# Two-stage network: convolution and attention mixers, then modulated attention and FFN layers

A Trainium2 kernel in Tile, and a series of changes to it. Each change is traced through the code, then its result is given.

The kernel runs two mixer layers with FFNs on 256 columns, then two layers of FFN, attention and FFN on 512 columns (256 for the queries of the last attention and for the last FFN), all kept in `xres`. Weights stream through `Stream`: a DMA fills one of three `wraw` slots, ScalarE writes the high part and VectorE the low part into five `wh`/`wl` slots, and `get`/`done` count tiles in and out. `mm3` forms each product from three matmuls on these parts and leaves out low times low. In attention, `tick` pipelines `scores`, `soft`, `trans` and `av` per unit, while the generator `products` fills TensorE with the query and output projections between them. PSUM is four `mm` and four `ax` banks, and the generated semaphores and slot releases order all engines.

## The inputs

The reference program's inputs, by name, type and shape:

~~~text
x: float32 [1, 256, 1024]
norm_mix_g: float32 [2, 1024]
w_in: float32 [2, 1024, 2832]
conv_w: float32 [2, 31, 256]
conv_b: float32 [2, 256]
conv_ln_g: float32 [2, 256]
conv_ln_b: float32 [2, 256]
moba_out_g: float32 [2, 256]
gla_gate_w: float32 [2, 16, 256]
gla_gate_b: float32 [2, 256]
gla_out_g: float32 [2, 512]
w_out: float32 [2, 1024, 1024]
norm_ffn_g: float32 [2, 1024]
ffn_w_up: float32 [2, 1024, 5632]
ffn_conv_w: float32 [2, 3, 5632]
ffn_conv_b: float32 [2, 5632]
ffn_w_down: float32 [2, 2816, 1024]
final_g: float32 [1024]
c_2: float32 [1, 1024]
ctx_2: float32 [1, 256, 1024]
c_ctx_2: float32 [1024]
w_ada_2: float32 [2, 1024, 9216]
b_ada_2: float32 [2, 9216]
norm_g_2: float32 [2, 3, 1024]
w_ffn_up_2: float32 [2, 2, 1024, 5632]
w_ffn_down_2: float32 [2, 2, 2816, 1024]
w_in_2: float32 [2, 1024, 2304]
w_out_2: float32 [2, 1024, 1024]
qk_norm_g_2: float32 [2, 4, 64]
na_rpb_2: float32 [2, 8, 15, 31]
wa_sink_2: float32 [2, 8]
~~~

## The kernel

This version passes the check below. Parts that the changes do not touch are left out, as marked.

~~~python
import math
from contextlib import ExitStack
import numpy as np
import concourse.bass as bass
import concourse.tile as tile
from concourse import mybir
from concourse._compat import with_exitstack
F32 = mybir.dt.float32
F32R = mybir.dt.float32r
BF16 = mybir.dt.bfloat16
I32 = mybir.dt.int32
AF = mybir.ActivationFunctionType
OP = mybir.AluOpType
AX = mybir.AxisListType
PSUM = bass.MemoryType.PSUM
DEPTH = 2
D = 1024
KT = 8
T1 = 256
T2 = 512
DFF = 2816
NFT = DFF // 128
MASKED = -(2.0 ** 100)
EPS = 1e-6
LN_EPS = 1e-5
def _offsets(sizes):
    cols, off = {}, 0
    for n, k in sizes:
        cols[n] = (off, k)
        off += k
    return cols, off
PV1, NPV1 = _offsets([(f"{n}{l}", k) for l in range(DEPTH) for n, k in (
    ("gmix", 8), ("gffn", 8), ("lng", 2), ("mobag", 2), ("glag", 4))] + [] +
    [(f"{n}{l}", k) for l in range(DEPTH) for n, k in (
        ("cw", 62), ("cb", 2), ("lnb", 2), ("fcw", 132), ("fcb", 44))])
NG1 = PV1["cw0"][0]
PV2, NPV2 = _offsets([(f"{n}{l}", k) for l in range(DEPTH) for n, k in (("ng", 24), ("qkg", 4))] + [("gfin", 8)] +
                     [(f"{n}{l}", k) for l in range(DEPTH) for n, k in (("bada", 72), ("sink", 8))])
NG2 = PV2["bada0"][0]
CA, NCA = _offsets([("o256", 128), ("o128", 128), ("bt", 128), ("suf", 128), ("cmask", 4)])
C32, NC32 = _offsets([("o1024", 128), ("ident", 128), ("blk64", 128), ("perm", 128), ("cos", 256), ("sin", 256)])
CB, NCB = _offsets([("ident", 128), ("causal", 128), ("wa0", 256), ("wa1", 256)])
NQ = 2
DOWN1 = [(0, 0), (0, 1), (1, 0), (1, 1), (0, 2), (1, 2)] + [(d, i) for d in range(2, 8) for i in range(3)]
FILL = ((2, 1, 1, 2, 1, 1), (2, 2, 2, 2))
XW = 640
X0 = 304
A0 = 48
SHIFT = 112
OFF_H = 16
OFF_V = 48
ORDER = {"start": "DAS", "mix0": "A", "ffn0": "DA", "mix1": "A", "ffn1": "DA", "f00": "DA", "at0": "", "f01": "A", "f10": "DA",
         "at1": "", "f11": ""}
class Stream:
    def __init__(self, nc, raw, split, items, rb, hb):
        self.nc, self.raw, self.split, self.items = nc, raw, split, items
        self.rb, self.hb = rb, hb
        self.di = self.si = self.gi = self.ndone = 0
        self.raws, self.parts, self.lows = {}, {}, []
    def late(self):
        while self.lows:
            lo, r, h, n = self.lows.pop(0)
            self.nc.vector.tensor_tensor(lo, r[:, :n], h, op=OP.subtract)
    def fetch(self, most=99):
        most += self.di
        while self.di < most and self.di < len(self.items) and self.di < self.si + self.rb - len(self.lows):
            src, n, _ = self.items[self.di]
            r = self.raw.tile([128, 1024], F32, name="wraw", tag="wraw", bufs=self.rb)
            self.nc.sync.dma_start(r[:, :n], src)
            self.raws[self.di] = r
            self.di += 1
    def pump(self, most=2):
        nc = self.nc
        self.late()
        room = self.si + most
        while True:
            self.fetch()
            if self.si in self.raws and self.si < min(room, self.ndone + self.hb):
                _, n, o = self.items[self.si]
                r = self.raws.pop(self.si)
                h = self.split.tile([128, 1024], F32R, name="wh", tag="wh", bufs=self.hb)
                lo = self.split.tile([128, 1024], F32R, name="wl", tag="wl", bufs=self.hb)
                h, lo = h[:, o:o + n], lo[:, o:o + n]
                nc.scalar.activation(h, r[:, :n], AF.Copy)
                self.lows.append((lo, r, h, n))
                self.parts[self.si] = (h, lo)
                self.si += 1
                if len(self.lows) == self.rb:
                    self.late()
                continue
            break
    def get(self, width):
        while self.gi >= self.si:
            self.pump()
        if self.gi >= self.si - len(self.lows):
            self.late()
        h, lo = self.parts.pop(self.gi)
        self.gi += 1
        return (h.rearrange("p (k f) -> p k f", f=width), lo.rearrange("p (k f) -> p k f", f=width))
    def done(self, n=1):
        self.ndone += n
        self.pump()
@with_exitstack
def body(ctx: ExitStack, tc: tile.TileContext, A, out, stop=None):
    nc = tc.nc
    V, S, PE, G = nc.vector, nc.scalar, nc.tensor, nc.gpsimd
# ... lines 107 to 115 left out
    def table(name):
        ins = S.preload_act_table_set(name)
        if ORDER[at[0]]:
            tc.keep_in_program_order(ins)
    order("start")
    cp = ctx.enter_context(tc.tile_pool(name="cp", bufs=1))
    wk = ctx.enter_context(tc.tile_pool(name="wk", bufs=2))
    raw = ctx.enter_context(tc.tile_pool(name="raw", bufs=1))
    spl = ctx.enter_context(tc.tile_pool(name="spl", bufs=1))
    ps = ctx.enter_context(tc.tile_pool(name="ps", bufs=1, space=PSUM))
    pools = {}
    def mm_bank():
        return ps.tile([128, 512], F32, name="mm", tag="mm", bufs=4)
    def ax_bank():
        return ps.tile([128, 512], F32, name="ax", tag="ax", bufs=4)
    items = []
    def whole(ap, n=1024):
        for i in range(ap.shape[0]):
            items.append((ap[i], n, 0))
    def down_items(ap, cuts, split):
        for d in range(8):
            k0 = 0
            for n in cuts:
                items.append((ap[d, :, k0 * 128:(k0 + n) * 128], n * 128, OFF_H if split and d >= 6 else 0))
                k0 += n
    for l in range(DEPTH):
        whole(A["w1in"][l])
        whole(A["w1out"][l])
        whole(A["w1up"][l])
        for d, i in DOWN1:
            items.append((A["w1dn"][l][d, :, i * 1024:min(i * 1024 + 1024, NFT * 128)], min(1024, NFT * 128 - i * 1024), 0))
    for l in range(DEPTH):
        for j in range(2):
            if j == 1:
                whole(A["w2k"][l])
                for half in range(2):
                    k0 = 0
                    for n in (3, 3, 2):
                        items.append((A["w2v"][l, half, :, k0 * 320:(k0 + n) * 320], n * 320, OFF_V))
                        k0 += n
                    whole(A["w2q"][l][NQ:] if half else A["w2q"][l][:NQ])
                whole(A["w2out"][l])
            for half in range(2):
                whole(A["w2up"][l, j, half])
                down_items(A["w2dn"][l, j, half], (6, 5), half == 1 and (l, j) != (DEPTH - 1, 1))
    RB, HB = 3, 5
    TAPS = 4
    st = Stream(nc, raw, spl, items, rb=RB, hb=HB)
    pv1s = cp.tile([128, NG1], F32, name="pv1s")
    S.dma_start(pv1s, A["pv1"][:, :NG1])
    table("natural_log_exp_and_others")
    xres = cp.tile([128, KT, T2], F32, name="xres")
    for k in range(0, KT, 2):
        nc.sync.dma_start(xres[:, k:k + 2, T1:], A["xT"][:, k:k + 2, :])
        if k == 0:
            st.fetch(1)
    st.fetch()
    xh = cp.tile([128, KT, XW], F32R, name="xh")
    xl = cp.tile([128, KT, XW], F32R, name="xl")
    cp.tile([128, 32], F32, name="gap")
    c32 = cp.tile([128, NC32], F32, name="c32")
    pv2 = cp.tile([128, NPV2], F32, name="pv2")
    cb = cp.tile([128, NCB], BF16, name="cbf")
    epst = cp.tile([128, 2], F32, name="epst")
    V.memset(epst[:, 0:1], EPS)
    V.memset(epst[:, 1:2], LN_EPS)
    def P(name, i=0, n=1):
        if name in PV2:
            return pv2[:, PV2[name][0] + i:PV2[name][0] + i + n]
        o = PV1[name][0] + i
        return pv1s[:, o:o + n] if o < NG1 else pv1[:, o - NG1:o - NG1 + n]
    def K(name):
        t, (o, k) = (c32, C32[name]) if name in C32 else (ca, CA[name])
        return t[:, o:o + k]
    def KB(name):
        o, k = CB[name]
        return cb[:, o:o + k]
    mods = [cp.tile([128, 2, 72], F32, name=f"mods{l}") for l in range(DEPTH)]
    gains = [cp.tile([128, 2, 3, 8], F32, name=f"gains{l}") for l in range(DEPTH)]
    gates = [cp.tile([128, 2, 3, 8], F32, name=f"gates{l}") for l in range(DEPTH)]
    class Conds:
        def __init__(self, pool, l, t0, n, steps):
            self.l, self.t, self.end, self.n, self.steps = l, t0, t0 + n, 2 * n, steps
            self.pool, self.todo, self.raws = pool, 0, []
            self.c = pool.tile([128, 2, D], F32, name="cbc")
            self.junk = pool.tile([128, D], BF16, name="junk")
# ... lines 202 to 205 left out
        def load(self):
            while len(self.raws) < 4 and self.t < self.end:
                r = self.pool.tile([128, D], F32, name="craw", tag="craw", bufs=2)
# ... lines 209 to 218 left out
        def step(self):
            self.todo += self.n
            while self.todo >= self.steps and self.raws:
                self.todo -= self.steps
                self.one()
        def finish(self):
            while self.raws:
                self.one()
# ... lines 227 to 232 left out
    def gate_end(l, j):
        for c in range(2):
            m = mods[l][:, c, 24 * j:24 * j + 24]
            V.tensor_tensor(m[:, 16:24], m[:, 16:24], P(f"bada{l}", 24 * j + 16, 8), op=OP.add)
            V.tensor_scalar(gates[l][:, c, j, :], m[:, 16:24], 0.5 if j != 1 else 1.0, None, op0=OP.mult)
    def cond_end(l, j):
        gain_end(l, j)
        gate_end(l, j)
    tables = ["natural_log_exp_and_others"]
    def lnexp():
        if tables[0] is None:
            tables[0] = "natural_log_exp_and_others"
            table(tables[0])
    def other():
        tables[0] = None
    def mm3(o, wh, wl, xh, xl, start, stop):
        PE.matmul(o, wh, xh, start=start, stop=False)
        PE.matmul(o, wh, xl, start=False, stop=False)
        PE.matmul(o, wl, xh, start=False, stop=stop)
    def rs_act(v, t, eps=0):
        w = pools["wk"].tile([128, pools["w"]], F32, name="w", tag="rw", bufs=2)
        lnexp()
        S.activation(w[:, :t], v, AF.Ln, bias=epst[:, eps:eps + 1])
        r = pools["wk"].tile([128, pools["w"]], F32, name="r", tag="r0", bufs=2)
# ... lines 257 to 259 left out
    def rs_dve(v, t, w, r, eps=0):
        V.scalar_tensor_tensor(w[:, :t], v, EPS if eps == 0 else LN_EPS, w[:, :t], op0=OP.add, op1=OP.mult)
        V.scalar_tensor_tensor(r[:, :t], w[:, :t], -3.0, r[:, :t], op0=OP.add, op1=OP.mult)
        return r
    def rs(v, t, eps=0):
        return rs_dve(v, t, *rs_act(v, t, eps), eps)
    def sq_tile():
        return pools["wk"].tile([128, pools["w"]], F32, name="sq", tag="sq", bufs=3 if pools["w"] == 256 else 2)
    def split2(h, lo, src):
        S.activation(h, src, AF.Copy)
        V.tensor_tensor(lo, src, h, op=OP.subtract)
    def new_acc(i=0):
        return wk.tile([128, 256], F32, name="acc", tag=f"acc{i}", bufs=1)
    def tmp():
        if pools["w"] == 256:
            return p1.tile([128, 256], F32, name="y", tag="u", bufs=4)
        return p2.tile([128, 512], F32, name="y2", tag="t2", bufs=3)
    def gemm_f(n, xh, xl, lo, hi, at=None):
        banks = []
        for i in range(0, n, 2):
# ... lines 280 to 291 left out
    HALF = ((1, 0, T1), (0, T1, T2))
    accs = [None, None]
    waiting = []
    def sq_res(h, d):
        _, a, b = HALF[h]
        if d == 0:
            accs[h] = new_acc(h)
            S.activation(accs[h], xres[:, d, a:b], AF.Square)
            return
        q = sq_tile()[:, :256]
        S.activation(q, xres[:, d, a:b], AF.Square)
        waiting.append((h, q))
        while len(waiting) > (0 if d == 7 else 1):
            i, q = waiting.pop(0)
            V.tensor_tensor(accs[i], accs[i], q, op=OP.add)
    def add_res2(h, d, bank, l, j, lo):
        c, a, b = HALF[h]
        V.scalar_tensor_tensor(xres[:, d, a:b], bank[:, a - lo:b - lo], gates[l][:, c, j, d:d + 1], xres[:, d, a:b],
                               op0=OP.mult, op1=OP.add)
# ... lines 311 to 335 left out
    def gain_x(d):
        g = gains[DEPTH - 1][:, 0, 2, d:d + 1]
        a = slice(A0, A0 + T1)
        S.activation(xh[:, d, a], xres[:, d, T1:], AF.Copy, scale=g)
        V.scalar_tensor_tensor(xl[:, d, a], xres[:, d, T1:], g, xh[:, d, a], op0=OP.mult, op1=OP.subtract)
    def norm_half(h, l, j):
        for _ in norm_steps(h, l, j):
            pass
    with ExitStack() as c1:
        p1 = c1.enter_context(tc.tile_pool(name="p1", bufs=1))
        pools["wk"], pools["w"] = p1, 256
        xin = xres[:, :, T1:]
        zero = p1.tile([128, 128], BF16, name="zero")
        V.memset(zero, 0.0)
        pv1 = p1.tile([128, NPV1 - NG1], F32, name="pv1")
        ca = p1.tile([128, NCA], F32, name="ca")
        gmask = p1.tile([128, 128], I32, name="gmask")
        n0 = C32["o1024"][0]
        G.dma_start(c32[:, n0:n0 + 128], A["c32"][:, n0:n0 + 128])
        def operand(k, gname, final=False):
            nonlocal acc, acc2
            x = xin[:, k, :]
# ... lines 358 to 378 left out
        def add_res(d, bank, gname):
            V.tensor_tensor(xin[:, d, :], bank[:, :T1], xin[:, d, :], op=OP.add)
            operand(d, gname, gname is None)
        def first_pair():
            rt = p1.tile([128, T1], F32, name="rn", tag="rn", bufs=1)
            held = {}
            def mean():
                held["v"] = ax_bank()
                PE.matmul(held["v"][:, :T1], K("o1024"), acc, start=True, stop=True)
                held["s"] = rs_act(held["v"][:, :T1], T1)
# ... lines 389 to 397 left out
        def warm(n):
            b = ax_bank()
            for _ in range(n):
                PE.matmul(b[:, :128], zero, zero, start=True, stop=True)
        def first_tiles():
            nonlocal acc
            warm(50)
            for k in range(KT):
                S.activation(xh[:, k, X0:X0 + T1], xin[:, k, :], AF.Copy, scale=P("gmix0", k))
                V.scalar_tensor_tensor(xl[:, k, X0:X0 + T1], xin[:, k, :], P("gmix0", k), xh[:, k, X0:X0 + T1],
                                       op0=OP.mult, op1=OP.subtract)
                if k == 1:
                    st.pump(1)
                    st.late()
            st.pump(1)
            st.late()
            banks = []
            for i in range(4):
                wh, wl = st.get(128)
                b = mm_bank()[:, :T1]
                for k in range(KT):
                    PE.matmul(b, wh[:, k, :], xh[:, k, X0:X0 + T1], start=(k == 0), stop=False)
                    PE.matmul(b, wh[:, k, :], xl[:, k, X0:X0 + T1], start=False, stop=False)
                for k in range(KT):
                    PE.matmul(b, wl[:, k, :], xh[:, k, X0:X0 + T1], start=False, stop=(k == KT - 1))
                banks.append(b)
                if i < 3:
                    st.pump(1)
                    st.late()
                if i == 0:
                    acc = new_acc(1)
                    S.activation(acc, xin[:, 0, :], AF.Square)
                    for k in range(1, KT):
                        q = sq_tile()[:, :T1]
                        S.activation(q, xin[:, k, :], AF.Square)
                        V.tensor_tensor(acc, acc, q, op=OP.add)
                    nc.sync.dma_start(pv1, A["pv1"][:, NG1:])
                    nc.sync.dma_start(c32[:, n0 + 128:], A["c32"][:, n0 + 128:])
                    nc.sync.dma_start(ca, A["ca"])
                    nc.sync.dma_start(pv2, A["pv2"])
                    nc.sync.dma_start(gmask, A["gmask"])
                    nc.sync.dma_start(cb, A["cbf"])
                if i == 2:
                    v = ax_bank()[:, :T1]
                    PE.matmul(v, K("o1024"), acc, start=True, stop=True)
                    rt = p1.tile([128, T1], F32, name="rn", tag="rn", bufs=1)
                    w, r = rs_act(v, T1)
                    V.scalar_tensor_tensor(w[:, :T1], v, EPS, w[:, :T1], op0=OP.add, op1=OP.mult)
                    V.scalar_tensor_tensor(rt, w[:, :T1], -3.0, r[:, :T1], op0=OP.add, op1=OP.mult)
            return rt, banks
        def mixer(mp, l):
            gw = mp.tile([17, 256], F32, name="gw")
            nc.sync.dma_start(gw, A["gate"][l])
            pg = mp.tile([32, T1], F32, name="pg")
            G.memset(pg, 1.0)
            at = mp.tile([128, 4, 2, 128], F32, name="at")
            G.memset(at, 0.0)
            hc = mp.tile([128, 2, 30 + T1], F32, name="hc")
            G.memset(hc[:, :, 0:30], 0.0)
            def glu(ct, bv, bg):
                sg = p1.tile([128, T1], F32, name="sg", tag="y", bufs=3)
                V.tensor_tensor(sg, bg[:, :T1], rt, op=OP.mult)
                V.tensor_tensor(hc[:, ct, 30:30 + T1], bv[:, :T1], rt, op=OP.mult)
                if ct == 0:
                    table("sigmoid_and_others")
                    other()
                S.activation(sg, sg, AF.Sigmoid)
                if l == 0:
                    st.done(2)
                V.tensor_tensor(hc[:, ct, 30:30 + T1], hc[:, ct, 30:30 + T1], sg, op=OP.mult)
            if l == 0:
                rt, banks = first_tiles()
# ... lines 470 to 472 left out
            else:
                rt, banks = first_pair()
                st.done(2)
                banks += gemm_f(2, xh, xl, X0, X0 + T1)
                glu(0, *banks[:2])
                st.done(2)
                glu(1, *banks[2:])
            rc_ps = ax_bank()
            for tt in range(2):
                PE.matmul(rc_ps[:, tt:tt + 1], rt[:, tt * 128:tt * 128 + 128], K("ident")[:, 0:1], start=True, stop=True)
            rc = mp.tile([128, 2], F32, name="rc")
# ... lines 484 to 488 left out
            acv = mp.tile([128, 2, T1], F32, name="acv")
# ... lines 490 to 499 left out
            def ftile(ev, n=TAPS):
# ... lines 501 to 503 left out
                conv(n)
            def vtiles(n, parts, width, dst, hooks):
                banks = [mm_bank() for _ in range(2)]
                k = 0
# ... lines 508 to 524 left out
            def pair(tag):
                return mp.tile([128, 512], F32, name=tag, tag=tag)
            def two(t):
                return t.rearrange("p (a b) -> p a b", a=2)
            qs, ks = pair("qs"), pair("ks")
            def evac(dst, f=1.0):
                return lambda b: V.scalar_tensor_tensor(dst, b[:, :T1], f, rt, op0=OP.mult, op1=OP.mult)
# ... lines 532 to 582 left out
            def parts(tt):
                kdm[tt] = mp.tile([128, 4, 256], F32, name="kdm", tag="kdm")
                for cc in range(4 if tt == 0 else 3):
                    S.activation(kdm[tt][:, cc, :], two(kd)[:, tt, :], AF.Copy, scale=K("cmask")[:, cc:cc + 1])
# ... lines 587 to 597 left out
            MQ = ((0, 128), (128, 384))
            def m_soft(h):
                s_ps = pst[h]
                nm = wk.tile([128, 2], F32, name="nm", tag="nm", bufs=4)
                sm = wk.tile([128, 2], F32, name="sm", tag="sm", bufs=4)
                p = mp.tile([128, 384], F32, name="p", tag="mp", bufs=2)
# ... lines 604 to 614 left out
            def m_trans(h):
# ... lines 616 to 619 left out
                pst[h] = mp.tile([128, 384], F32, name="pt", tag="mpt", bufs=2)
                S.activation(pst[h], t_ps[:, 0:384], AF.Copy)
            mo = {}
            def m_av(j):
# ... lines 624 to 632 left out
                om = p1.tile([128, T1], F32, name="om", tag="u", bufs=4)
# ... lines 634 to 637 left out
            mp.tile([128, 56], F32, name="gapy")
            yh = mp.tile([128, KT, T1], F32R, name="yh")
            yl = mp.tile([128, KT, T1], F32R, name="yl")
# ... lines 641 to 645 left out
            def m_norm(j):
                om, v, (w, r) = mo[j]
                r = rs_dve(v[:, :T1], T1, w, r)
                y = p1.tile([128, T1], F32, name="y", tag="y", bufs=3)
# ... lines 650 to 656 left out
            vs = mp.tile([128, 2, 512], F32, name="vs")
            sta = mp.tile([128, 2, 8, 128], F32, name="sta")
# ... lines 659 to 706 left out
            def g_sq(par):
                s4 = wk.tile([128, 4], F32, name="s4", tag="s4", bufs=2)
# ... lines 709 to 713 left out
                w4 = wk.tile([128, 4], F32, name="w4", tag="w4", bufs=2)
                r4 = wk.tile([128, 4], F32, name="r4", tag="r4", bufs=2)
# ... lines 716 to 726 left out
            def g_trans(par):
                gps[par] = ax_bank()
                for i in range(4):
                    PE.transpose(gps[par][:, i * 128:i * 128 + 128], on[par][:, i * 128:i * 128 + 128], K("ident"))
            sr = mp.tile([128, 4, T1], F32, name="sr", tag="kdm")
            def g_out(par):
                for dt in range(2):
                    h = 2 * dt + par
                    y = p1.tile([128, T1], F32, name="y", tag="y", bufs=3)
# ... lines 736 to 738 left out
            def rtile(j):
                ftile(evac(sr[:, j, :]))
# ... lines 741 to 777 left out
            for ct in range(2):
                y = p1.tile([128, T1], F32, name="y", tag="y", bufs=3)
# ... lines 780 to 799 left out
        for l in range(DEPTH):
            if l:
                order("mix1")
            with tc.tile_pool(name=f"mp{l}", bufs=1) as mp:
# ... lines 804 to 808 left out
            with ExitStack() as cf:
                fp = cf.enter_context(tc.tile_pool(name=f"fp{l}", bufs=1))
                hids = []
                us, flight = {}, []
                def stages(t, bank):
                    f, w = t // 2, lambda j: P(f"fcw{l}", 3 * t + j)
                    u0 = p1.tile([128, T1], F32, name="u0", tag="y", bufs=3)
                    u = us[t] = fp.tile([128, T1], F32, name="u", tag="uf", bufs=5)
# ... lines 817 to 830 left out
                    hh = fp.tile([128, T1], F32R, name="hh", tag=f"hh{f}")
                    hl = fp.tile([128, T1], F32R, name="hl", tag=f"hl{f}")
# ... lines 833 to 890 left out
    p2 = ctx.enter_context(tc.tile_pool(name="p2", bufs=1))
    pools["wk"], pools["w"] = p2, 512
    def both_norms(acc, acc2):
# ... lines 894 to 902 left out
        gain = wk.tile([128, 8], F32, name="gg", tag="gg", bufs=1)
# ... lines 904 to 912 left out
    def first_group(n, lo, l, j):
# ... lines 914 to 916 left out
        for h in range(2):
# ... lines 918 to 920 left out
            for i in range(0, n, 2):
                while len(ch) < min(n, i + 2):
                    ch.append(st.get(128))
                for k in range(KT):
                    if (h, i, k) == at:
                        first_norm() if (l, j) == (0, 0) else norm_half(1, l, j)
                    for bk, (wh, wl) in zip(banks[i:i + 2], ch[i:i + 2]):
                        mm3(bk[:, a - lo:b - lo], wh[:, k, :], wl[:, k, :], xh[:, k, a:b], xl[:, k, a:b],
                            k == 0, k == KT - 1)
        return banks
    def down(d0, parts, rhs, l, j, lo, sq, hook, step=lambda: None):
        nk = sum(parts)
        hs = [h for h in range(2) if HALF[h][1] >= lo]
        end = sq is None
        split = sq and len(hs) == 2
        def fin(h, d, b):
            add_res2(h, d, b, l, j, lo)
            if (l, j) == (DEPTH - 1, 1):
                gain_x(d)
            if sq:
                sq_res(h, d)
            if end:
                nc.sync.dma_start(out[:, d, :], xres[:, d, T1:])
        for d in range(d0, 6 if split else 8):
            b = mm_bank()
            k = 0
            for _ in parts:
                wh, wl = st.get(128)
                for kk in range(wh.shape[1]):
                    rh, rl = rhs(k, lo, T2)
                    mm3(b[:, :T2 - lo], wh[:, kk, :], wl[:, kk, :], rh, rl, k == 0, k == nk - 1)
                    k += 1
                if k < nk:
                    st.done()
                    step()
            for h in hs:
                fin(h, d, b)
            st.done()
            step()
        if not split:
            for _ in hook():
                pass
            return
        ch = {d: [st.get(128) for _ in parts] for d in (6, 7)}
        banks = {d: mm_bank() for d in (6, 7)}
        g = iter(())
        def go(n):
            for _ in range(n):
                next(g, None)
        for h in range(2):
            _, a, c = HALF[h]
            for d in (6, 7):
                k = 0
                for wh, wl in ch[d]:
                    for kk in range(wh.shape[1]):
                        if (h, d, k) == (0, 6, nk // 2):
                            st.pump()
                        if (h, d, k) == (1, 6, nk // 2):
                            st.pump()
                            g = hook()
                            go(2)
                        rh, rl = rhs(k, a, c)
                        mm3(banks[d][:, a - lo:c - lo], wh[:, kk, :], wl[:, kk, :], rh, rl, k == 0, k == nk - 1)
                        k += 1
                    if h == 1 and k < nk:
                        st.done()
                fin(h, d, banks[d])
                if h == 1:
                    go(1 if d == 6 else 2)
                    st.done()
                    if d == 6:
                        go(2)
        for _ in g:
            pass
        st.late()
    NH = NFT // 2
    def ffn2(fp, l, j, lo, hook):
        t = T2 - lo
        end = (l, j) == (DEPTH - 1, 1)
        conds = None
        lo1, hi1 = (lo + SHIFT, T2 + SHIFT) if end else (lo, T2)
        h0 = A0 if end else 0
        def deferred(n):
            banks = [mm_bank() for _ in range(n)]
            for i in range(0, n, 2):
                ch = [st.get(128) for _ in range(2)]
# ... lines 1007 to 1016 left out
        def deferred_out(bg, bu, r):
            g, u = (fp.tile([128, T1], F32, name=n, tag=n, bufs=2) for n in ("dg", "du"))
            bias = wk.tile([128, 2], F32, name="nm", tag="nm", bufs=4)
# ... lines 1020 to 1027 left out
        def pair_out(bg, bu):
            g = p2.tile([128, 512], F32, name="g2", tag="t2", bufs=3)
# ... lines 1030 to 1033 left out
        def split_g(g):
            hh = fp.tile([128, 512], F32R, name="hh2", tag="hh2", bufs=NH + 1)
            hl = fp.tile([128, 512], F32R, name="hl2", tag="hl2", bufs=NH + 1)
# ... lines 1037 to 1039 left out
        def conds_step(n=1):
            for _ in range(n if conds else 0):
                conds.step()
# ... lines 1043 to 1089 left out
    def attention(ap, l, hook):
# ... lines 1091 to 1093 left out
        qkg = ap.tile([128, 2], F32, name="qkg")
        for i in range(2):
            V.tensor_scalar(qkg[:, i:i + 1], P(f"qkg{l}", 2 * i), -0.25, None, op0=OP.mult)
        nsink = ap.tile([128, 8], F32, name="nsink")
        V.tensor_scalar(nsink, P(f"sink{l}", 0, 8), -1.0, None, op0=OP.mult)
        ys = ap.tile([128, 6, T2], F32, name="yatt")
        kT = ys[:, 0:5, :]
        ks = [ap.tile([128, 5, T2], F32R, name=f"ks{hh}") for hh in range(2)]
        va = ap.tile([128, 4, 640], F32, name="va")
        LO, HI = slice(0, 64), slice(64, 128)
        def split_k(i):
            for h, o, kh in ((LO, HI, ks[0]), (HI, LO, ks[1])):
                S.activation(kh[h, i, :], kT[h, i, :], AF.Copy)
                V.tensor_tensor(kh[o, i, :], kT[h, i, :], kh[h, i, :], op=OP.subtract)
        def split_q(j, q):
            parts = [ap.tile([128, t], F32R, name="qs", tag=f"qs{i}", bufs=NQ) for i in range(4)]
            for h, o, qh, ql in ((LO, HI, parts[0], parts[2]), (HI, LO, parts[1], parts[3])):
                S.activation(qh[h, :], q[h, :], AF.Copy)
                S.activation(qh[o, :], q[h, :], AF.Copy)
                V.tensor_tensor(ql[h, :], q[h, :], qh[h, :], op=OP.subtract)
                V.tensor_tensor(ql[o, :], q[h, :], qh[h, :], op=OP.subtract)
            qs[j] = parts
        def qk_norm(bank, t, gain, dst, rope, split):
            q = sq_tile()
            S.activation(q[:, :t], bank[:, :t], AF.Square)
            S.activation(dst, bank[:, :t], AF.Copy, scale=gain)
            state = {}
            def mean():
                state["v"] = ax_bank()
                PE.matmul(state["v"][:, :t], K("blk64"), q[:, :t], start=True, stop=True)
                state["rs"] = rs_act(state["v"][:, :t], t)
            def mul():
                r = rs_dve(state["v"][:, :t], t, *state["rs"])
                V.tensor_tensor(dst, dst, r[:, :t], op=OP.mult)
            xd = dst[:, t - 256:t]
            def turn():
                state["p"] = ax_bank()
                PE.matmul(state["p"][:, :256], K("perm"), xd, start=True, stop=True)
                V.tensor_tensor(xd, xd, K("cos"), op=OP.mult)
            def add():
                a = p2.tile([128, 512], F32, name="rp", tag="t2", bufs=3)
                V.tensor_tensor(a[:, :256], state["p"][:, :256], K("sin"), op=OP.mult)
                V.tensor_tensor(xd, xd, a[:, :256], op=OP.add)
            return [mean, mul] + ([turn, add] if rope else []) + [split]
        rq = {}
        def q_norm(bank, j, dst):
# ... lines 1140 to 1144 left out
            def mean():
# ... lines 1146 to 1149 left out
                w, r = (state.setdefault(i, ap.tile([128, 8], F32, name=i, tag=i, bufs=NQ + 1)) for i in ("qw", "qr"))
# ... lines 1151 to 1162 left out
            def turn():
                state["p"] = ax_bank()
                PE.matmul(state["p"][:, :256], K("perm"), xd, start=True, stop=True)
                V.tensor_tensor(xd, xd, K("cos"), op=OP.mult)
            def add():
                a = p2.tile([128, 512], F32, name="rp", tag="t2", bufs=3)
                V.tensor_tensor(a[:, :256], state["p"][:, :256], K("sin"), op=OP.mult)
                V.tensor_tensor(xd, xd, a[:, :256], op=OP.add)
# ... lines 1171 to 1177 left out
        def k_start(i):
            kn[i] = qk_norm(kT[:, i, :], T2, P(f"qkg{l}", 1 if i < 4 else 3), kT[:, i, :], i == 4, lambda: split_k(i))
        for i in range(5):
            todo += [lambda i=i: k_start(i)] + [lambda i=i, s=s: kn[i][s]() for s in range(3 if i < 4 else 5)]
        def side(n):
            for _ in range(min(n, len(todo))):
                todo.pop(0)()
# ... lines 1185 to 1193 left out
        def load_bias(j, hh):
            if j < 4:
                tb = ap.tile([128, 2, 256], F32, name="rpb", tag="rpb", bufs=2)
                S.dma_start(tb, A["rpb"][l, 2 * j + hh])
                rpb[j, hh] = tb
# ... lines 1199 to 1202 left out
        def scores(u):
            na = u.j < 4
            kt = u.j if na else 4
            qh, ql = qs[u.j][u.hh], qs[u.j][2 + u.hh]
            def prod(o, q0, nk, stop):
                PE.matmul(o, qh[:, q0:q0 + 128], ks[u.hh][:, kt, :nk], start=True, stop=False)
                PE.matmul(o, ql[:, q0:q0 + 128], ks[u.hh][:, kt, :nk], start=False, stop=stop)
            u.s = mm_bank()
            if u.qt is None:
                for q in range(2):
                    prod(u.s[:, q * 256:q * 256 + 256], q * 128, 256, True)
            else:
                q0 = (0 if last else 256) + u.qt * 128
                prod(u.s, q0, T2, na)
                if not na:
                    PE.matmul(u.s[:, 256:512], KB("ident"), KB(f"wa{u.qt}"), start=False, stop=True)
        def soft(u):
            na = u.j < 4
            u.nm = wk.tile([128, 2], F32, name="nm", tag="nm", bufs=4)
            u.sm = wk.tile([128, 2], F32, name="sm", tag="sm", bufs=4)
            u.p = ap.tile([128, 512], F32, name="p2", tag="p2", bufs=3)
            u.segs = [(0, 256), (256, 512)] if u.qt is None else [(0, 512)]
            n = len(u.segs)
            r, ri = rq[u.j]
            c = u.hh if u.qt is None or last else 4 + u.hh
            c += 2 * (u.qt or 0)
            if na and u.qt is not None:
                V.scalar_tensor_tensor(u.s[:, 256:512], rpb[u.j, u.hh][:, u.qt, :], ri[:, c:c + 1], u.s[:, 256:512],
                                       op0=OP.mult, op1=OP.add)
            V.tensor_reduce(u.nm[:, :n], u.s.rearrange("p (q k) -> p q k", q=n), axis=AX.X, op=OP.max, negate=True)
            sink = None if na else P(f"sink{l}", (u.j - 4) + 4 * u.hh)
            V.tensor_tensor(u.nm[:, :n], u.nm[:, :n], r[:, c:c + 2 * n - 1:2], op=OP.mult)
            if not na:
                i = (u.j - 4) + 4 * u.hh
                V.tensor_scalar(u.nm[:, :n], u.nm[:, :n], nsink[:, i:i + 1], None, op0=OP.min)
            lnexp()
            for i, (a, b) in enumerate(u.segs):
                S.activation(u.p[:, a:b], u.s[:, a:b], AF.Exp, bias=u.nm[:, i:i + 1], scale=r[:, c + 2 * i:c + 2 * i + 1],
                             accum_out=u.sm[:, i:i + 1])
            if not na:
                u.es = wk.tile([128, 2], F32, name="es", tag="es", bufs=4)
                S.activation(u.es[:, :n], u.nm[:, :n], AF.Exp, bias=sink)
# ... lines 1245 to 1251 left out
        def trans(u):
# ... lines 1253 to 1255 left out
            if u.qt is None:
                pt = ap.tile([128, 2, 256], F32, name="ptc", tag="ptc", bufs=2)
# ... lines 1258 to 1260 left out
            else:
                if u.qt == 0:
                    pts[u.j, u.hh, "x"] = ap.tile([128, 4, 256], F32, name="ptx", tag="ptx", bufs=2)
# ... lines 1264 to 1269 left out
        def vcol(j, hh):
            return (2 * j + hh) * 64 if j < 4 else 512 + hh * 64
        fin = {"q": False, "ys": [], "done": 0}
        off = SHIFT if last else 0
        def split_out(j, a, src):
            a1 = a + off
            split2(xh[:, j, a1:a1 + 256], xl[:, j, a1:a1 + 256], src)
        def av(j, which):
# ... lines 1278 to 1286 left out
            else:
                S.activation(ys[:, j, a:a + 256], o_ps[:, :256], AF.Copy)
                fin["ys"].append((j, a))
        qs, pts, steps = {}, {}, []
        def products():
            for j in range(8):
                wh, wl = st.get(128)
                b = mm_bank()
                for k in range(KT):
                    mm3(b[:, :t], wh[:, k, :], wl[:, k, :], xh[:, k, qlo:T2], xl[:, k, qlo:T2], k == 0, k == KT - 1)
                    if k < KT - 1:
                        yield
                qT = ap.tile([128, t], F32, name="qT", tag="qT", bufs=1)
                steps.append(q_norm(b, j, qT))
                st.done()
                yield
            fin["q"] = True
            ch = [st.get(128) for _ in range(2)]
            bk = [mm_bank() for _ in range(2)]
            for k in range(KT):
                for j, a in fin["ys"]:
                    if j == k:
                        split_out(k, a, ys[:, k, a:a + 256])
                yield
                while fin["done"] <= k:
                    yield "wait"
                for b, (wh, wl) in zip(bk, ch):
                    mm3(b[:, :t], wh[:, k, :], wl[:, k, :], xh[:, k, qlo + off:T2 + off], xl[:, k, qlo + off:T2 + off],
                        k == 0, k == KT - 1)
            for i, b in enumerate(bk):
                for h in range(2):
                    if HALF[h][1] >= qlo:
                        add_res2(h, i, b, l, 1, qlo)
                        if last:
                            gain_x(i)
                        sq_res(h, i)
            if last:
                sh = mods[l][:, 0, 48:56]
                for i in range(A0 + T1, A0 + T1 + 2):
                    S.activation(xh[:, :, i], sh, AF.Copy)
                    V.tensor_tensor(xl[:, :, i], sh, xh[:, :, i], op=OP.subtract)
            st.done(2)
        gen = products()
        def run(n):
            for _ in range(n):
                if next(gen, None) == "wait":
                    return
        def values(half):
            vb = [mm_bank() for _ in range(4)]
            k = 0
            for i in range(3):
                wh, wl = st.get(320)
                for kk in range(wh.shape[1]):
                    for tt in range(4):
                        a, b_ = xh[:, k, tt * 128:tt * 128 + 128], xl[:, k, tt * 128:tt * 128 + 128]
                        o = vb[tt][:, :320]
                        PE.matmul(o, a, wh[:, kk, :], start=(k == 0), stop=False)
# ... lines 1344 to 1367 left out
        p1_, p2_, p3_ = None, None, []
        def tick(u, n):
            nonlocal p1_, p2_, p3_
            if u is not None:
                scores(u)
            if p1_ is not None:
                scale(p1_)
            run(n // 2)
            if u is not None:
                soft(u)
            if p2_ is not None:
                trans(p2_)
            run(n - n // 2)
            for j, w in p3_:
                av(j, w)
                if w == "x":
                    fin["done"] = j + 1
            p3_ = []
            if p2_ is not None and p2_.hh == 1 and p2_.qt in (None, 1):
                p3_ = [(p2_.j, "c" if p2_.qt is None else "x")]
            p2_, p1_ = p1_, u
        for j in range(8):
            units = [(hh, None) for hh in range(2)] if not last else []
            units += [(hh, qt) for hh in range(2) for qt in range(2)]
            for i, (hh, qt) in enumerate(units):
                u = Unit()
                u.j, u.hh, u.qt = j, hh, qt
                tick(u, FILL[l][i])
                if i == 0:
                    load_bias(j + 1, 0)
                for _ in range(2 if last and i == 2 else 1):
                    if steps and not steps[0]:
                        steps.pop(0)
                    if steps:
# ... lines 1402 to 1404 left out
        for _ in range(4):
            tick(None, 2)
        for _ in gen:
            pass
        down(2, (8,), lambda k, a, b: (xh[:, k, a + off:b + off], xl[:, k, a + off:b + off]), l, 1, qlo, True, hook)
    for l in range(DEPTH):
        last = l == DEPTH - 1
        qlo = T1 if last else 0
        order(f"f{l}0")
        with tc.tile_pool(name=f"f{l}0", bufs=1) as fp:
            ffn2(fp, l, 0, 0, lambda: norm_steps(0, l, 1))
        if stop == f"f{l}0":
            nc.sync.dma_start(out, xres[:, :, T1:])
            return
        order(f"at{l}")
        with tc.tile_pool(name=f"at{l}", bufs=1) as ap:
            attention(ap, l, lambda: iter(()) if last else norm_steps(0, l, 2))
        if stop == f"a{l}":
            nc.sync.dma_start(out, xres[:, :, T1:])
            return
        order(f"f{l}1")
        with tc.tile_pool(name=f"f{l}1", bufs=1) as fp:
# ... lines 1427 to 1430 left out
def _cols(v):
    return np.ascontiguousarray(v.reshape(-1, 128).T)
def _tiles(w, width=128):
    k, n = w.shape
    return np.ascontiguousarray(
        w.reshape(k // 128, 128, n // width, width).transpose(2, 1, 0, 3)).reshape(n // width, 128, -1)
def constants():
# ... lines 1438 to 1448 left out
    c["perm"] = (p[:, None] ^ 16) == p[None]
    inv = np.float32(10000.0) ** (-np.arange(0, 32, 2, dtype=np.float32) / np.float32(32))
    t = np.arange(256)
    pos = np.stack([(t // 64).astype(np.float32), (t % 64).astype(np.float32)])
    within = p % 64
    ang = (pos[within // 32] * inv[within % 16][:, None]).astype(np.float32)
    c["cos"] = np.cos(ang)
    c["sin"] = np.sin(ang) * np.where(within % 32 < 16, -1, 1)[:, None]
    c["cmask"] = p[:, None] // 32 == np.arange(4)[None]
    ca, c32 = (np.concatenate([np.asarray(c[n], np.float32) for n in names], 1) for names in (CA, C32))
    m = {}
    m["ident"] = np.eye(128)
    m["causal"] = np.where(p[None] > p[:, None], MASKED, 0)
    k = np.arange(256)
    for q in range(2):
        m[f"wa{q}"] = np.where(np.abs(k[None] - (p + 128 * q)[:, None]) > 128, MASKED, 0)
    cbf = np.concatenate([np.asarray(m[n], np.float32) for n in CB], 1).astype(ml_dtypes.bfloat16)
    return ca, c32, cbf, np.asarray(same & (p[:, None] <= p[None]), np.int32)
def na_index():
    q = (np.arange(128)[:, None] + 128 * np.arange(2)[None])[..., None]
    k = np.arange(256)
    row = k // 64 - q // 64 + 7
    qc, kc = q % 64, k % 64
    c0 = np.clip(qc - 8, 0, 48)
    return row, np.where((kc >= c0) & (kc < c0 + 16), kc - qc + 15, 31)
def pack(i):
    a = {}
    g = {k: np.asarray(v) for k, v in i.items()}
    a["xT"] = np.ascontiguousarray(g["x"][0].T.reshape(8, 128, 256).transpose(1, 0, 2))
    a["ctxT"] = np.ascontiguousarray(g["ctx_2"][0].T.reshape(8, 128, 256).transpose(1, 0, 2))
# ... lines 1479 to 1481 left out
    for l in range(DEPTH):
# ... lines 1483 to 1491 left out
        c2[f"qkg{l}"] = np.stack([np.tile(g["qk_norm_g_2"][l, j], 2) for j in range(4)], 1)
# ... lines 1493 to 1534 left out
_STOP = None
def kernel(**inputs):
# ... lines 1537 to 1540 left out
    for name, a in pack(inputs).items():
        a = np.ascontiguousarray(a)
        arrays[f"in_{name}"] = a
        aps[name] = nc.dram_tensor(f"in_{name}", a.shape, mybir.dt.from_np(a.dtype), kind="ExternalInput").ap()
    out = nc.dram_tensor("out_0", (128, KT, T1), F32, kind="ExternalOutput").ap()
# ... lines 1546 to 1551 left out
~~~

## The check

Each version is built for the chip and then run in the instruction-level simulator with its race detector on. The run must end, and the outputs must be finite and agree with the reference within bounds. A version can fail by a data race (a PSUM bank conflict among them), a semaphore race, a deadlock, NaN or inf, wrong values, a read of memory that it has not written, or a refusal by the build. The simulator fills memory that was never written with NaN and refuses most reads of bytes that still belong to an earlier tile. Tile gives a tile its slot at its first write; tiles of one tag take their slots in the order in which the code first writes them, while other ready work may be reordered; a deadlock over slots is found when the kernel is built.

## Change 1, to the kernel above

~~~diff
--- before.py
+++ after.py
@@ -39,7 +39,7 @@
 NG2 = PV2["bada0"][0]
 CA, NCA = _offsets([("o256", 128), ("o128", 128), ("bt", 128), ("suf", 128), ("cmask", 4)])
 C32, NC32 = _offsets([("o1024", 128), ("ident", 128), ("blk64", 128), ("perm", 128), ("cos", 256), ("sin", 256)])
-CB, NCB = _offsets([("ident", 128), ("causal", 128), ("wa0", 256), ("wa1", 256)])
+CB, NCB = _offsets([("ident", 128), ("causal", 128), ("wa0", 128), ("wa1", 128)])
 NQ = 2
 DOWN1 = [(0, 0), (0, 1), (1, 0), (1, 1), (0, 2), (1, 2)] + [(d, i) for d in range(2, 8) for i in range(3)]
 FILL = ((2, 1, 1, 2, 1, 1), (2, 2, 2, 2))
@@ -1111,7 +1111,6 @@
                 S.activation(qh[h, :], q[h, :], AF.Copy)
                 S.activation(qh[o, :], q[h, :], AF.Copy)
                 V.tensor_tensor(ql[h, :], q[h, :], qh[h, :], op=OP.subtract)
-                V.tensor_tensor(ql[o, :], q[h, :], qh[h, :], op=OP.subtract)
             qs[j] = parts
         def qk_norm(bank, t, gain, dst, rope, split):
             q = sq_tile()
@@ -1204,18 +1203,21 @@
             na = u.j < 4
             kt = u.j if na else 4
             qh, ql = qs[u.j][u.hh], qs[u.j][2 + u.hh]
-            def prod(o, q0, nk, stop):
+            def prod(o, q0, nk, mask=None):
                 PE.matmul(o, qh[:, q0:q0 + 128], ks[u.hh][:, kt, :nk], start=True, stop=False)
-                PE.matmul(o, ql[:, q0:q0 + 128], ks[u.hh][:, kt, :nk], start=False, stop=stop)
+                if mask:
+                    mask()
+                PE.matmul(o, ql[:, q0:q0 + 128], ks[u.hh][:, kt, :nk], start=False, stop=True)
             u.s = mm_bank()
             if u.qt is None:
                 for q in range(2):
-                    prod(u.s[:, q * 256:q * 256 + 256], q * 128, 256, True)
+                    prod(u.s[:, q * 256:q * 256 + 256], q * 128, 256)
             else:
                 q0 = (0 if last else 256) + u.qt * 128
-                prod(u.s, q0, T2, na)
-                if not na:
-                    PE.matmul(u.s[:, 256:512], KB("ident"), KB(f"wa{u.qt}"), start=False, stop=True)
+                c = 384 - 128 * u.qt
+                prod(u.s, q0, T2, None if na else
+                     lambda: PE.matmul(u.s[:, c:c + 128], KB("ident"), KB(f"wa{u.qt}"), start=False, stop=False,
+                                       skip_group_check=True))
         def soft(u):
             na = u.j < 4
             u.nm = wk.tile([128, 2], F32, name="nm", tag="nm", bufs=4)
@@ -1459,9 +1461,8 @@
     m = {}
     m["ident"] = np.eye(128)
     m["causal"] = np.where(p[None] > p[:, None], MASKED, 0)
-    k = np.arange(256)
     for q in range(2):
-        m[f"wa{q}"] = np.where(np.abs(k[None] - (p + 128 * q)[:, None]) > 128, MASKED, 0)
+        m[f"wa{q}"] = np.where(np.abs(p[None] + 128 * (1 - q) - (p + 128 * q)[:, None]) > 128, MASKED, 0)
     cbf = np.concatenate([np.asarray(m[n], np.float32) for n in CB], 1).astype(ml_dtypes.bfloat16)
     return ca, c32, cbf, np.asarray(same & (p[:, None] <= p[None]), np.int32)
 def na_index():
~~~

The change narrows `wa0` and `wa1` to 128 columns, issues the mask matmul between the two score products, and drops the subtraction that wrote `ql[o, :]` in `split_q`. Two things are to be checked: whether the 128 columns from `c` hold every masked key of each `u.qt`, and whether every partition of `ql` that `prod` reads has been written with a finite, intended value.

`u.s[:, 256:512]` holds 256 keys, and the old `wa{q}` masked those with `np.abs(k[None] - (p + 128 * q)[:, None]) > 128`. For `q` 0 that needs `k > p + 128`, so keys 129 to 255; for `q` 1 it needs `k < p`, so keys 0 to 126. `c = 384 - 128 * u.qt` selects columns 384 to 511 and 256 to 383, the halves that hold those keys, and `p[None] + 128 * (1 - q)` numbers their keys correctly. The first product has `start=True` and the two later matmuls add, so the mask holds.

`ql` is a new `[128, t]` tile of tag `qs2` or `qs3` for each head. Its only remaining write is the subtraction into `ql[h, :]`: partitions 0 to 63 of `parts[2]`, 64 to 127 of `parts[3]`. `prod` passes `ql[:, q0:q0 + 128]`, all 128 partitions.

The second matmul of the first `scores` therefore reads 64 partitions of a `qs` tile that no line wrote, in a pool opened after `f{l}0` gave up its space. On a chip it would multiply leftover bits by `ks[u.hh]`.

Verdict: it reads memory that it has not written, or goes out of bounds.

Result: the version read memory that it had not written, or went out of bounds.

~~~text
RuntimeError: Attempt to read data for sbuf tensor qs_11752 (id: 1602) accessed memory that's potentially conflicting with
  - junk_8609 (line 201, id: 1175)
~~~

## Change 2, to the kernel above

~~~diff
--- before.py
+++ after.py
@@ -1105,8 +1105,12 @@
             for h, o, kh in ((LO, HI, ks[0]), (HI, LO, ks[1])):
                 S.activation(kh[h, i, :], kT[h, i, :], AF.Copy)
                 V.tensor_tensor(kh[o, i, :], kT[h, i, :], kh[h, i, :], op=OP.subtract)
+        lows = [[ap.tile([128, t], F32R, name=f"ql{i}{hh}") for hh in range(2)] for i in range(NQ)]
+        for i in range(NQ):
+            for hh, o in enumerate((HI, LO)):
+                G.memset(lows[i][hh][o, :].bitcast(F32), 0.0)
         def split_q(j, q):
-            parts = [ap.tile([128, t], F32R, name="qs", tag=f"qs{i}", bufs=NQ) for i in range(4)]
+            parts = [ap.tile([128, t], F32R, name="qs", tag=f"qs{i}", bufs=NQ) for i in range(2)] + lows[j % NQ]
             for h, o, qh, ql in ((LO, HI, parts[0], parts[2]), (HI, LO, parts[1], parts[3])):
                 S.activation(qh[h, :], q[h, :], AF.Copy)
                 S.activation(qh[o, :], q[h, :], AF.Copy)
~~~

The change takes the two `ql` operands of `split_q` from four fixed tiles in `lows`, picked by `j % NQ`, and has GPSIMD zero one half of each beforehand. Two things are to be checked: whether all reads of `lows[j % NQ]` by `scores` for head `j` precede its rewriting for `j + NQ`, and whether each `G.memset` on `[o, :]` lands before the `split_q` subtraction into the same half.

`lows` holds four `[128, t]` tiles, as many as `qs2` and `qs3` took with `NQ` slots each. Heads `j` and `j + 2` share a pair, and conflicting accesses to one tile are ordered as the code traces them. `split_q` needs `qT`, which `products` creates on a head's eighth `next`: seven yields in the `k` loop, one after it. The items place only heads 0 and 1 (`A["w2q"][l][:NQ]`) before the second half of `w2v`, so the ticks drive `products` from head 2. Each row of `FILL` sums to eight, so head `j + 2` gets its `qT` in the closing `run(n - n // 2)` of head `j`'s last unit, after `scores(u)`. The rewrite follows every read and waits for it.

The memsets cover `HI` of `lows[i][0]` and `LO` of `lows[i][1]`, the halves that `split_q` calls `o` for `parts[2]` and `parts[3]`. They are traced before any `split_q`, so the vector write to the same bytes waits on GPSIMD. Both subtractions remain, so all 128 partitions carry the query's low part.

Verdict: it passes the check.

Result: the version passed the check.

## Change 3, on top of change 2

~~~diff
--- before.py
+++ after.py
@@ -39,7 +39,7 @@
 NG2 = PV2["bada0"][0]
 CA, NCA = _offsets([("o256", 128), ("o128", 128), ("bt", 128), ("suf", 128), ("cmask", 4)])
 C32, NC32 = _offsets([("o1024", 128), ("ident", 128), ("blk64", 128), ("perm", 128), ("cos", 256), ("sin", 256)])
-CB, NCB = _offsets([("ident", 128), ("causal", 128), ("wa0", 256), ("wa1", 256)])
+CB, NCB = _offsets([("ident", 128), ("causal", 128), ("wa0", 128), ("wa1", 128)])
 NQ = 2
 DOWN1 = [(0, 0), (0, 1), (1, 0), (1, 1), (0, 2), (1, 2)] + [(d, i) for d in range(2, 8) for i in range(3)]
 FILL = ((2, 1, 1, 2, 1, 1), (2, 2, 2, 2))
@@ -1115,7 +1115,6 @@
                 S.activation(qh[h, :], q[h, :], AF.Copy)
                 S.activation(qh[o, :], q[h, :], AF.Copy)
                 V.tensor_tensor(ql[h, :], q[h, :], qh[h, :], op=OP.subtract)
-                V.tensor_tensor(ql[o, :], q[h, :], qh[h, :], op=OP.subtract)
             qs[j] = parts
         def qk_norm(bank, t, gain, dst, rope, split):
             q = sq_tile()
@@ -1208,18 +1207,21 @@
             na = u.j < 4
             kt = u.j if na else 4
             qh, ql = qs[u.j][u.hh], qs[u.j][2 + u.hh]
-            def prod(o, q0, nk, stop):
+            def prod(o, q0, nk, mask=None):
                 PE.matmul(o, qh[:, q0:q0 + 128], ks[u.hh][:, kt, :nk], start=True, stop=False)
-                PE.matmul(o, ql[:, q0:q0 + 128], ks[u.hh][:, kt, :nk], start=False, stop=stop)
+                if mask:
+                    mask()
+                PE.matmul(o, ql[:, q0:q0 + 128], ks[u.hh][:, kt, :nk], start=False, stop=True)
             u.s = mm_bank()
             if u.qt is None:
                 for q in range(2):
-                    prod(u.s[:, q * 256:q * 256 + 256], q * 128, 256, True)
+                    prod(u.s[:, q * 256:q * 256 + 256], q * 128, 256)
             else:
                 q0 = (0 if last else 256) + u.qt * 128
-                prod(u.s, q0, T2, na)
-                if not na:
-                    PE.matmul(u.s[:, 256:512], KB("ident"), KB(f"wa{u.qt}"), start=False, stop=True)
+                c = 384 - 128 * u.qt
+                prod(u.s, q0, T2, None if na else
+                     lambda: PE.matmul(u.s[:, c:c + 128], KB("ident"), KB(f"wa{u.qt}"), start=False, stop=False,
+                                       skip_group_check=True))
         def soft(u):
             na = u.j < 4
             u.nm = wk.tile([128, 2], F32, name="nm", tag="nm", bufs=4)
@@ -1463,9 +1465,8 @@
     m = {}
     m["ident"] = np.eye(128)
     m["causal"] = np.where(p[None] > p[:, None], MASKED, 0)
-    k = np.arange(256)
     for q in range(2):
-        m[f"wa{q}"] = np.where(np.abs(k[None] - (p + 128 * q)[:, None]) > 128, MASKED, 0)
+        m[f"wa{q}"] = np.where(np.abs(p[None] + 128 * (1 - q) - (p + 128 * q)[:, None]) > 128, MASKED, 0)
     cbf = np.concatenate([np.asarray(m[n], np.float32) for n in CB], 1).astype(ml_dtypes.bfloat16)
     return ca, c32, cbf, np.asarray(same & (p[:, None] <= p[None]), np.int32)
 def na_index():
~~~

The change drops the subtraction into `ql[o, :]`, narrows `wa0` and `wa1` to 128 columns, and issues the mask matmul between the two score products. Two things are to be checked: whether `ql[o, :]` in every tile of `lows` holds zeros at each `prod`, and whether the mask at column `c`, added before the `ql` product, covers every masked key and accumulates onto the `qh` product.

Two lines write a tile of `lows`: the `G.memset` of `[o, :]` and the subtraction into `ql[h, :]`. The memset zeroes `HI` of `lows[i][0]` and `LO` of `lows[i][1]`, which are `o` for `parts[2]` and `parts[3]`. The names `ql{i}{hh}` differ, so no other tile rotates into these bytes, and the zeros last for all eight heads; each `prod` waits on the memset as on any write. `ks[u.hh]` has the key's low part in `o`, so zeros remove only low times low, the term `mm3` omits too.

Key `k` is masked for `qt` 0 when `k > p + 128`, keys 129 to 255, and for `qt` 1 when `k < p`, keys 0 to 126. `c` is 384 and 256, and the 128 columns from there hold those keys. By the Trainium skill's page "PSUM — Partial Sum Buffer", a `start=True` matmul leaves its columns' bits set and a later one without it adds. The `qh` product sets all 512; the mask adds -2^100, which the `ql` product cannot move. `cb` and `cbf` both have 512 columns.

Verdict: it passes the check.

Result: the version passed the check.

## Change 4, on top of change 3

~~~diff
--- before.py
+++ after.py
@@ -1105,16 +1105,13 @@
             for h, o, kh in ((LO, HI, ks[0]), (HI, LO, ks[1])):
                 S.activation(kh[h, i, :], kT[h, i, :], AF.Copy)
                 V.tensor_tensor(kh[o, i, :], kT[h, i, :], kh[h, i, :], op=OP.subtract)
-        lows = [[ap.tile([128, t], F32R, name=f"ql{i}{hh}") for hh in range(2)] for i in range(NQ)]
-        for i in range(NQ):
-            for hh, o in enumerate((HI, LO)):
-                G.memset(lows[i][hh][o, :].bitcast(F32), 0.0)
         def split_q(j, q):
-            parts = [ap.tile([128, t], F32R, name="qs", tag=f"qs{i}", bufs=NQ) for i in range(2)] + lows[j % NQ]
+            parts = [ap.tile([128, t], F32R, name="qs", tag=f"qs{i}", bufs=NQ) for i in range(4)]
             for h, o, qh, ql in ((LO, HI, parts[0], parts[2]), (HI, LO, parts[1], parts[3])):
                 S.activation(qh[h, :], q[h, :], AF.Copy)
                 S.activation(qh[o, :], q[h, :], AF.Copy)
                 V.tensor_tensor(ql[h, :], q[h, :], qh[h, :], op=OP.subtract)
+                V.tensor_tensor(ql[o, :], q[h, :], qh[h, :], op=OP.subtract)
             qs[j] = parts
         def qk_norm(bank, t, gain, dst, rope, split):
             q = sq_tile()
~~~

The change removes `lows` and its memsets, takes all four `split_q` operands from the rotating `qs{i}` tags again, and restores the subtraction into `ql[o, :]`. Two things are to be checked: whether the two subtractions write every partition of `ql` that `prod` reads, and whether `NQ` slots per `qs{i}` tag suffice for each head's operands to live until its last `scores` call.

`LO` is partitions 0 to 63 and `HI` is 64 to 127. For `parts[2]` the two subtractions write `LO` and then `HI`, for `parts[3]` `HI` and then `LO`, over all `t` columns and before `qs[j] = parts`. So `ql[:, q0:q0 + 128]` finds 128 written partitions. Both halves carry the query's low part; `ks[u.hh]` has the key's high part in `h` and its low part in `o`, so the `ql` matmul adds low times high and low times low to what `qh` gave. The mask between them still adds with `start=False` inside the same bank.

Each tag `qs0` to `qs3` gets one tile per head and has two slots. Head `j + 2` takes the slot of head `j`, which is released when the last `scores` matmul of head `j` has read it. Those matmuls need `qs[j]`, `ks`, `cb` and an `mm` bank; nothing in them comes from `split_q` of head `j + 2`. Head `j + 1` keeps the other slot meanwhile. The wait runs only from the later head to the earlier one, so no circle closes.

Verdict: it passes the check.

Result: the version passed the check.

## Change 5, on top of change 3

~~~diff
--- before.py
+++ after.py
@@ -1115,6 +1115,7 @@
                 S.activation(qh[h, :], q[h, :], AF.Copy)
                 S.activation(qh[o, :], q[h, :], AF.Copy)
                 V.tensor_tensor(ql[h, :], q[h, :], qh[h, :], op=OP.subtract)
+                V.tensor_tensor(ql[o, :], q[h, :], qh[h, :], op=OP.subtract)
             qs[j] = parts
         def qk_norm(bank, t, gain, dst, rope, split):
             q = sq_tile()
~~~

The change restores the subtraction that writes `ql[o, :]` in `split_q`, where `ql` is now a fixed tile of `lows` whose `[o, :]` half was zeroed once by `G.memset`. Two things are to be checked: whether the scores stay right when `ql[o, :]` holds the low part of `q` instead of zeros, and whether rewriting `lows[j % NQ]` follows every `scores` read for head `j - NQ`.

`split_k` stores the key's high part in `kh[h, i, :]` and the rest of `kT[h, i, :]`, its low part, in `kh[o, i, :]`, where `kh` is one of the two `ks`. `qh` carries the query's high part in both halves, so the first matmul gives high times high plus high times low. The `ql` matmul adds low times high from `h`; with the query's low part in `o` it adds low times low as well, and the sum is the complete product. The half written is the zeroed one, `HI` of `parts[2]` and `LO` of `parts[3]`; the memset is traced earlier on the same bytes, so the vector write waits for it.

The restored line stands directly behind the subtraction into `ql[h, :]`, which already rewrites the same tile in the version it starts from. Each `ql` matmul of `scores` reads both halves at once, so whatever read is traced before the first subtraction is traced before the second. `products` takes eight `next` calls to reach a head's `qT`, the items place heads 0 and 1 before the second half of `w2v`, so that the ticks start at head 2, and each row of `FILL` sums to eight, so head `j` is split after the last `scores` of head `j - NQ`.

Verdict: it passes the check.

Result: the version passed the check.
